# A change to a kernel

A Trainium2 kernel in raw Bass. Each change is traced through the code before it is run; then its result is given, and at the end why.

## The inputs

From the reference program:

~~~python
D_MODEL = 1024
BATCH = 1
SEQ = 1024
DEPTH = 1
GRID_W = 64
CTX_LEN = 256
H_A = 8
KV_A = 2
G_A = H_A // KV_A
DH_A = 64
WINDOW = 128
BLOCK = 128
BAND = BLOCK + 2 * WINDOW
H_B = 8
NOPE_B = 64
ROPE_B = 32
V_B = 64
Q_RANK = 384
KV_RANK = 256
MLA_SCALE = (NOPE_B + ROPE_B) ** -0.5
W_QA = H_A * DH_A
W_KA = KV_A * DH_A
W_VA = KV_A * DH_A
IN_WIDTHS = (W_QA, W_KA, W_VA, Q_RANK, KV_RANK, ROPE_B)
IN_DIM = sum(IN_WIDTHS)
SPLIT_POINTS = tuple(int(v) for v in np.cumsum(IN_WIDTHS)[:-1])
MIX_DIM = H_A * DH_A + H_B * V_B
N_EXPERTS = 16
CAP_FACTOR = 2
D_FF = 512
ROPE_BASE = 10000.0
EPS = 1e-6
CHUNK = 64
GDN_HEADS = 4
GDN_DK = 128
GDN_DV = 128
GDN_CONV = 4
ATT_HEADS = 8
ATT_DH = 64
ATT_BAND = 9
REL_CLIP = 128
D_FF_2 = 2816
FFN_CONV = 3
KEY_A = GDN_HEADS * GDN_DK
VAL_A = GDN_HEADS * GDN_DV
WIDTH_B = ATT_HEADS * ATT_DH
IN_SIZES = (KEY_A, KEY_A, VAL_A, VAL_A, GDN_HEADS, GDN_HEADS,
            WIDTH_B, WIDTH_B, WIDTH_B, D_MODEL, D_MODEL)
D_IN = sum(IN_SIZES)
def setup_inputs(seed=0):
    out = dict(first_inputs(seed))
    for name, value in second_inputs(seed + 1).items():
        if name != "x":
            out[name + "_2"] = value
    return out
def setup_inputs(seed=0):
    import zlib
    import numpy as np
    out = dict(_drawn_inputs(seed))
    spreads = {}
    factors = {'ctx': 2.696,
     'b_mod': 6.66,
     'norm_attn': 8.0,
     'norm_ffn': 6.896,
     'sink': 8.0,
     'q_norm': 8.0,
     'kv_norm': 8.0,
     'w_q_up': 2.856,
     'norm_mix_w_2': 4.714,
     'gdn_norm_w_2': 7.558,
     'norm_ffn_w_2': 13.36,
     'conv_ffn_b_2': 14.256,
     'norm_final_w_2': 7.48,
     'rel_bias_2': 3.419}
    for name, (base, spread) in spreads.items():
        noise = np.random.default_rng([zlib.crc32(name.encode()), seed]).standard_normal(out[name].shape)
        drawn = base * np.exp(spread * noise) if base else spread * noise
        out[name] = __import__('jax').numpy.asarray(drawn.astype(out[name].dtype))
    for name, factor in factors.items():
        out[name] = (out[name] * factor).astype(out[name].dtype)
    return out
~~~

## The kernel

This version passes the check below. Parts that the changes do not touch are left out, as marked.

~~~python
import numpy as np
import concourse.bass as bass
from concourse import mybir
F32 = mybir.dt.float32
BF16 = mybir.dt.bfloat16
U32 = mybir.dt.uint32
I32 = mybir.dt.int32
ALU = mybir.AluOpType
ACT = mybir.ActivationFunctionType
AX = mybir.AxisListType
P = 128
D = 1024
KD = D // P
SEQ, CTX = 1024, 256
NT, NC = SEQ // P, CTX // P
NK = NT + NC
BANK = 512
# ... lines 18 to 20 left out
HB, NOPE, ROPE, VB_ = 8, 64, 32, 64
# ... lines 22 to 24 left out
W_Q, W_K, W_V, W_CKV, W_KR, W_CQ = 0, 512, 640, 768, 1024, 1056
W_IN = 1440
NE, CAP, FF = 16, 128, 512
KF = FF // P
GH, GDK = 4, 128
CHUNK = 64
HS, DS = 8, 64
LEAD = 512
# ... lines 33 to 35 left out
    def __init__(self, eng, sem):
        self.eng, self.sem, self.n = eng, sem, 0
# ... lines 38 to 46 left out
    def __init__(self, nc):
        self.nc = nc
        self.ps = nc.alloc_psum_tensor("banks", [P, 8 * BANK], F32)
        self.base = -(-nc.sbuf_base // 64) * 64
        self.words = (nc.sbuf_usable_end - self.base) // 32 * 8
        self.mine = []
    def sem(self, name):
        self.mine.append(self.nc.alloc_semaphore(name))
        return self.mine[-1]
# ... lines 56 to 61 left out
    def area(self, name, at, *shape, dtype=F32, parts=P):
        n = int(np.prod(shape)) * (2 if dtype == BF16 else 4) // 4
        assert at + n <= self.words, (name, at, n, self.words)
        return self.nc.alloc_sbuf_tensor_at(name, [parts, *shape], dtype, offset=self.base + 4 * at)
    def bank(self, b, n=BANK):
        return self.ps[:, BANK * b:BANK * b + n]
# ... lines 68 to 82 left out
        def _(act):
            for i in range(0, len(groups), 2):
                pieces, target, scale, shift = groups[i]
                act.wait_ge(tp, i + 1)
                src = c.ps[0:target.shape[0], BANK * (i % 8):BANK * (i % 8) + P * len(pieces)]
                nc.scalar.activation(target, src, ACT.Identity, scale=1.0 if scale is None else scale,
                                     bias=0.0 if shift is None else shift).then_inc(by_act, 1)
# ... lines 90 to 104 left out
        last = nc.tensor.matmul(out[32 * (q % 4):32 * (q % 4) + 32, :], silu[:, q, :], w[:, q, :], start=q < 4, stop=q >= 4, skip_group_check=True)
# ... lines 106 to 109 left out
    cleared, silu, sums, copied, columns, link, scales = (c.sem(f"mod_{s}") for s in ("cleared", "silu", "sums", "copied", "columns", "link", "scales"))
    squared, rooted, inverted, normed, turned, by_act, by_dve = (
        c.sem(f"rows_{s}") for s in ("squared", "rooted", "inverted", "normed", "turned", "by_act", "by_dve"))
# ... lines 113 to 191 left out
def project_in(c, k, d, x, junk, slab, part):
# ... lines 193 to 195 left out
    mm, vec, copied, sq, scaled, sd, rs, link, turn = (c.sem(f"in_{s}") for s in
                                                       ("product", "rotated", "copied", "squares", "scaled", "root", "recip", "banks", "link"))
    squared, rooted, inverted, normed, turned, by_act, by_dve = (
        c.sem(f"late_rows_{s}") for s in ("squared", "rooted", "inverted", "normed", "turned", "by_act", "by_dve"))
    SET = 4 * BANK
# ... lines 201 to 318 left out
            def turned_out(slot):
                i = 2 * slot + 1
                dve.wait_ge(turned, i + 1)
                scale, shift = factors(i)
                nc.vector.tensor_scalar(target(i), bank_of(i), scale, shift, ALU.mult, ALU.add).then_inc(by_dve, 1)
# ... lines 324 to 363 left out
            def turned_out(slot):
                i = 2 * slot
                act.wait_ge(turned, i + 1)
                scale, shift = factors(i)
                nc.scalar.activation(target(i), bank_of(i), ACT.Identity, scale=scale, bias=shift).then_inc(by_act, 1)
# ... lines 369 to 401 left out
def project_up(c, k, d, which):
    nc = c.nc
    mm, act_done, vec, kr, link = (c.sem(f"up{which}_{s}") for s in ("product", "copied", "rotated", "shared", "link"))
# ... lines 405 to 458 left out
            def _(pool):
                src = k.kr_key[:, :, :].unsqueeze(2).to_broadcast([P, NK, HB, ROPE])
                for t in range(n):
                    nc.gpsimd.tensor_copy(k.b_tok[:, t, :, NOPE:QKB], src[:, t]).then_inc(kr, 1)
                pool.wait_ge(kr, n)
class Pair:
    def __init__(self, q, keys, values, out, masks=(), sink=None, bias=None):
        self.q, self.keys, self.values, self.out = q, keys, values, out
        self.masks, self.sink, self.bias = masks, sink, bias
        self.tiles = len(values[0])
def attend_pairs(c, k, name, pairs, bufs, bias_in=None, before=None):
    nc = c.nc
    scored, apart, negmax, exped, sunk, inverted, evened, turned, out_act, out_dve, mixed, taken, link = (
        c.sem(f"{name}_{s}") for s in ("scored", "apart", "negmax", "exped", "sunk", "inverted", "evened", "turned", "out_act", "out_dve",
                                       "mixed", "taken", "link"))
    prob, probT, col, pre = bufs
    n = len(pairs)
    TURN, SET = 6, 3
# ... lines 477 to 487 left out
    def scores(u, e, a, m):
        at = SET * BANK * (u % 2) + e * second(u) + a
        return c.ps[:, at:at + m]
    def both(u):
        at = SET * BANK * (u % 2)
# ... lines 493 to 503 left out
    def product(v):
        return c.bank(TURN + use_of_product[v] % 2, P)
    def turn_bank(g, m):
        at = BANK * (TURN + use_of_piece[g] % 2)
        return c.ps[:, at:at + m]
# ... lines 509 to 511 left out
    with nc.Block(no_gpsimd_drain=True) as block:
# ... lines 513 to 515 left out
        def _(pe):
            def turn(s, part):
# ... lines 518 to 526 left out
            for s in range(-2, n + 1):
                u = s + 2
                if u < n:
# ... lines 530 to 533 left out
                    for e, a, key in pair.keys:
# ... lines 535 to 538 left out
                        last = nc.tensor.matmul(scores(u, e, a, m), pair.q[e], key, start=bank not in begun, stop=True,
                                                skip_group_check=True)
# ... lines 541 to 544 left out
                    for e, a, mask in pair.masks:
                        last = nc.tensor.matmul(scores(u, e, a, P), k.ident_bf[:, :], mask, start=False, stop=True,
                                                skip_group_check=True)
# ... lines 548 to 550 left out
                if s >= 1:
# ... lines 552 to 559 left out
                    tiles = pairs[v].tiles
# ... lines 561 to 577 left out
        def _(dve):
            step = Chain(dve, link)
            def inverse(v):
                st = col[:, v % 4]
# ... lines 582 to 586 left out
            for s in range(-2, n + 1):
                u = s + 2
                if u < n:
                    pair, st = pairs[u], col[:, u % 4]
                    dve.wait_ge(scored, u + 1)
                    if u >= 4:
                        dve.wait_ge(evened, 2 * (u - 3))
                    if pre is None:
                        step(nc.vector.reduce_max(st[:, 0, :], both(u), AX.X, negate=True))
                        step(nc.vector.scalar_tensor_tensor(st[:, 1, :], pair.sink, -1.0, st[:, 0, :], ALU.mult, ALU.min))
                        nc.vector.tensor_tensor(st[:, 3, :], pair.sink, st[:, 1, :], ALU.add).then_inc(negmax, 1)
                    else:
                        if u == 0:
                            dve.wait_ge(bias_in, 16)
                        if u >= 2:
                            dve.wait_ge(exped, 2 * (u - 1))
                        m = P * pair.tiles
                        for e in range(2):
                            step.put(nc.vector.tensor_tensor_reduce(out=pre[:, u % 2, e, 0:m], in0=scores(u, e, 0, m), in1=pair.bias[e],
                                                                    scale=1.0, scalar=NEG, op0=ALU.add, op1=ALU.max,
                                                                    accum_out=st[:, 0, e:e + 1]))
                        step.wait()
                        nc.vector.tensor_scalar(st[:, 1, :], st[:, 0, :], -1.0, None, ALU.mult).then_inc(negmax, 1)
# ... lines 610 to 613 left out
                if s >= 1:
                    v = s - 1
                    dve.wait_ge(mixed, v + 1)
                    nc.vector.tensor_copy(pairs[v].out, product(v)).then_inc(taken, 1)
# ... lines 618 to 620 left out
        def _(pool):
            for s, pair in enumerate(pairs):
                m = P * pair.tiles
                pool.wait_ge(inverted, s + 1)
                for e in range(2):
                    nc.gpsimd.tensor_tensor(prob[:, s % 3, e, 0:m], prob[:, s % 3, e, 0:m], col[:, s % 4, 0, e:e + 1].to_broadcast([P, m]),
                                            ALU.mult).then_inc(evened, 1)
        @block.scalar
        def _(act):
            for s in range(-2, n):
                if s >= 0:
                    piece_out(act, s, 0, lambda o, i: nc.scalar.activation(o, i, ACT.Identity), out_act)
                u = s + 2
                if u < n:
                    pair, st = pairs[u], col[:, u % 4]
                    act.wait_ge(negmax, u + 1)
                    if pair.sink is not None:
                        nc.scalar.activation(st[:, 4, :], st[:, 3, :], ACT.Exp).then_inc(sunk, 1)
                    if u >= 3:
                        act.wait_ge(turned, of_pair[u - 3][-1] + 1)
                    m = P * pair.tiles
# ... lines 642 to 770 stand in the diff
    F = k.F
    x_all, later_x = c.area("x_all", F, 4, D), c.area("x_later", F + 36096, 6, D)
    k.hT = c.area("hT", F + 10240, KD, SEQ)
    k.hcT = c.area("hcT", F + 18432, KD, CTX)
    k.w_in = [c.area(f"w_in{i}", F + 20480 + 4096 * i, KD, n) for i, n in enumerate((512, 512, W_IN - 1024))]
    k.junk = k.tmp
    k.w_in_in = [c.sem(f"w_in_in{i}") for i in range(3)]
    k.w_out_in = [c.kept_sem(f"w_out_in{i}") for i in range(2)]
    k.late_in = c.sem("late_constants_in")
    k.tile_in = [c.kept_sem(f"tile_in{t}") for t in range(NK)]
    k.up_in = {"q": c.sem("w_q_up_in"), "kv": c.sem("w_kv_up_in")}
    first_rows(c, k, d, x_all, later_x, c.area("wmod_ring", F + 32000, 3, KD, BANK), c.area("mod_parts", F + 44288, 4, BANK))
    k.qk_tok = c.area("qk_tok", F, NK, 640)
    k.lat_tok = c.area("lat_tok", F + 33024, NK, 640)
    k.kr_key = c.area("kr_key", F + 6400, NK, ROPE)
    k.v_a = c.area("v_a", F + 6720, NK, 128)
    k.raw = c.area("raw", F + 8000, 2, 928)
    k.lstat = c.area("lstat", F + 9856, 3, NK, 2)
# ... lines 789 to 810 left out
    k.OT = c.area("OT", F + 38832, KD, SEQ)
    bufs = (c.area("prob", F + 30464, 3, 2, 5 * P), c.area("probT", F + 34304, 2, 10 * P), c.area("softmax_columns", F + 36864, 4, 5, 2), None)
# ... lines 813 to 816 left out
    for j in range(4):
        for qt in range(NT):
# ... lines 819 to 822 left out
            if m == 3 * P:
                keys = [(0, 2 * BANK // 2, band[0][:, 2 * P:3 * P]), (1, CTX, band[1]), (0, 0, ctx[0]), (1, P, ctx[1][:, P:CTX]),
                        (0, CTX, band[0][:, 0:2 * P]), (1, 0, ctx[1][:, 0:P])]
            else:
                keys = [(0, 0, ctx[0]), (1, 0, ctx[1]), (0, CTX, band[0]), (1, CTX, band[1])]
            masks = []
            for e in range(2):
                if lo < qt:
                    masks.append((e, CTX, k.mask_prev[:, :]))
                if hi > qt:
                    masks.append((e, CTX + P * (hi - lo), k.mask_next[:, :]))
            tiles = [0, 1] + [NC + t for t in range(lo, hi + 1)]
            pairs.append(Pair([k.qT_a[64 * e:64 * e + 64, j, P * qt:P * qt + P] for e in range(2)], keys,
                              [[k.v_a[:, t, 64 * e:64 * e + 64] for t in tiles] for e in range(2)],
                              k.OT[:, j, P * qt:P * qt + P], masks,
                              k.sink[:, :].rearrange("p (e j) -> p j e", e=2)[:, j, :]))
    attend_pairs(c, k, "window", pairs, bufs, before=up_weights)
    k.b_tok = c.area("b_tok", F + 6720, NK, HB, QKB)
    k.qT_b = c.area("qT_b", F + 30464, HB, SEQ, parts=QKB)
    project_up(c, k, d, "q")
    groups = [([k.b_tok[:, t, h, :] for t in g(t0)], k.qT_b[:, h, P * t0:P * t0 + BANK], QKB ** -0.5, None)
              for t0 in (0, 4) for h in range(HB)]
    transpose_groups(c, "turn_qb", groups, k.ident)
    k.v_b = c.area("v_b", F + 14400, NK, 512)
    project_up(c, k, d, "kv")
    k.kT_b = c.area("kT_b", F + 19520, HB, NK * P, parts=QKB)
# ... lines 849 to 862 stand in the diff
        c.sem(f"mix_{s}") for s in ("product", "gated", "summed", "squared", "rooted", "inverted", "normed", "turned", "h_by_act", "h_by_dve",
                                    "logits"))
    shifted, exped, soft, lists, ranked, listed, link = (
        c.sem(f"route_{s}") for s in ("shifted", "exped", "soft", "lists", "ranked", "listed", "link"))
    xn_out, y_out, router_in = [c.sem(f"xn_out{i}") for i in range(4)], c.sem("x1_out"), c.sem("router_in")
    x1, xn, h2T, junk, stat = k.x1, k.xn, k.h2T, k.junk, k.stat
    aff, affT, vals, idxs, idxf, rev, cols, sel = k.route
    wg, wu, wd = k.expert_w
    rated, rows_out = c.sem("route_rated"), c.sem("route_rows_out")
    slab_in, slab_summed, slab_out, gate_made, gate_out = (c.sem(f"gate_f_{s}") for s in ("slab_in", "summed", "copied", "made", "out"))
# ... lines 873 to 875 left out
    with nc.Block(no_gpsimd_drain=True) as block:
        @block.sync
        def _(sp):
            for t in range(NT):
                sp.dma_start(x1[:, t, :], d["x"][0, P * t:P * t + P, :]).then_inc(k.tile_in[t], 16)
            sp.dma_start(k.w_out[1][:, :, :], d["w_out"][1]).then_inc(k.w_out_in[1], 16)
# ... lines 882 to 906 left out
        def _(pe):
            def mix(half, t):
                i = NT * half + t
                if i >= 4:
                    pe.wait_ge(gated, i - 3)
                for q in range(KD):
                    last = nc.tensor.matmul(c.bank(i % 4), k.OT[:, q, P * t:P * t + P], k.w_out[half][:, q, :], start=q == 0, stop=q == KD - 1)
                last.then_inc(product, 1)
            def turn(t):
                pe.wait_ge(normed, t + 1)
                if t:
                    pe.wait_ge(h_by_act, t)
                    pe.wait_ge(h_by_dve, t)
                for q in range(KD):
                    last = nc.tensor.transpose(c.ps[:, 4 * BANK + P * q:4 * BANK + P * q + P], xn[:, t % 4, P * q:P * q + P], k.ident[:, :])
                last.then_inc(turned, 1)
# ... lines 923 to 933 left out
            def pick(t):
                pe.wait_ge(rows_out, t + 1)
                nc.tensor.matmul(c.bank(6 + t // 4)[:, NE * (t % 4):NE * (t % 4) + NE], k.rated[:, t % 2, :], k.pick16[:, :], start=True, stop=True,
                                 skip_group_check=True).then_inc(logits, 1)
# ... lines 938 to 969 left out
        def _(act):
            def turned_out(t):
                act.wait_ge(turned, t + 1)
                if t >= 2:
                    act.wait_ge(rated, t - 1)
                for q in range(4):
                    last = nc.scalar.activation(h2T[:, t % 2, q, :], c.ps[:, 4 * BANK + P * q:4 * BANK + P * q + P], ACT.Identity,
                                                scale=k.scale_f[:, q:q + 1], bias=k.mod[:, 16 + q, 0:1])
                last.then_inc(h_by_act, 1)
            def exponents(b):
                act.wait_ge(shifted, b + 1)
                a = aff[:, :, 32 * b:32 * b + NE]
                nc.scalar.activation(a, a, ACT.Exp).then_inc(exped, 1)
# ... lines 983 to 1005 left out
            for i in range(2):
                act.wait_ge(slab_summed, i + 1)
                nc.scalar.activation(k.gate_part[i][:, :], c.bank(i), ACT.Identity).then_inc(slab_out, 1)
            for i in range(2):
                act.wait_ge(gate_made, i + 1)
                nc.scalar.activation(k.gate_f[:, BANK * i:BANK * i + BANK], c.bank(2 + i), ACT.Identity).then_inc(gate_out, 1)
        @block.vector
        def _(dve):
            step = Chain(dve, link)
            def mixed(half, t):
# ... lines 1016 to 1021 left out
                if i >= 2:
                    dve.wait_ge(summed, i - 1)
                nc.vector.tensor_tensor(tmp, c.bank(i % 4), k.gate_a[:, at], ALU.mult).then_inc(gated, 1)
                dve.wait_ge(gated, i + 1)
                nc.vector.tensor_tensor(x1[:, t, at], tmp, x1[:, t, at], ALU.add).then_inc(summed, 1)
            def turned_out(t):
# ... lines 1028 to 1034 left out
            def normed_tile(t):
                dve.wait_ge(rooted, t + 1)
                nc.vector.reciprocal(stat[:, 2, t:t + 1], stat[:, 1, t:t + 1]).then_inc(inverted, 1)
                dve.wait_ge(inverted, t + 1)
# ... lines 1039 to 1042 left out
            def soften(b, part):
                a, s = aff[:, :, 32 * b:32 * b + NE], cols[:, :, 4 * b:4 * b + 4]
                wide = lambda x: x.unsqueeze(2).to_broadcast([P, 4, NE])
                if part == 0:
                    dve.wait_ge(logits, 4 * b + 4)
                    if b == 0:
                        dve.wait_ge(rows_out, 5)
                    lg = c.bank(6 + b)[:, 0:4 * NE].rearrange("p (t e) -> p t e", e=NE)
                    step(nc.vector.reduce_max(s[:, 0, :], lg, AX.X))
                    nc.vector.tensor_tensor(a, lg, wide(s[:, 0, :]), ALU.subtract).then_inc(shifted, 1)
                else:
                    dve.wait_ge(exped, b + 1)
# ... lines 1055 to 1063 stand in the diff
                if t:
                    turned_out(t - 1)
                if t < NT:
                    normed_tile(t)
                if t == 6:
                    soften(0, 0)
                if t == 7:
                    soften(0, 1)
# ... lines 1072 to 1075 left out
            for r in range(NR):
                top = vals[:, 8 * r:8 * r + 8]
                step(nc.vector.max(top, affT[:, :]))
                step.put(nc.vector.max_index(idxs[:, 8 * r:8 * r + 8], top, affT[:, :]))
                if r < NR - 1:
                    step(nc.vector.match_replace(affT[:, :], top, affT[:, :], -1.0))
# ... lines 1082 to 1104 left out
        def _(sp):
            sp.dma_start(k.norm_rows[:, :], d["norm_final"]).then_inc(k.norm_rows_in, 16)
            for e in range(3, NE):
                sp.wait_ge(s["hidden"], e - 2)
                sp.dma_start(wg[e % 3][:, :, :], d["w_gate"][e]).then_inc(k.wg_in[e % 3], 16)
                sp.dma_start(wu[e % 3][:, :, :], d["w_up"][e]).then_inc(k.wg_in[e % 3], 16)
                sp.wait_ge(s["down"], e - 2)
                sp.dma_start(wd[e % 3][:, :, :], d["w_down"][e]).then_inc(k.wd_in[e % 3], 16)
# ... lines 1113 to 1225 left out
def between_blocks(c, k, d, loads, x, xw, junk, stat, hT, w_z, w_ba, ring, ring_in):
    nc = c.nc
    squared, weighed, weighed_sq, rooted, inverted, scaled, passed, rooted2, inverted2, normed, turned, by_act, by_dve = (
# ... lines 1229 to 1231 left out
    with nc.Block(no_gpsimd_drain=True) as block:
# ... lines 1233 to 1250 left out
        def _(act):
# ... lines 1252 to 1257 left out
            def turned_out(g):
                act.wait_ge(turned, g + 1)
                for q in range(4):
                    last = nc.scalar.activation(hT[:, q, 2 * P * g:2 * P * g + 2 * P], turned_at(g, q), ACT.Identity, scale=k.norm_mix[:, q:q + 1])
                last.then_inc(by_act, 1)
# ... lines 1263 to 1280 left out
        def _(dve):
# ... lines 1282 to 1299 left out
            def turned_out(g):
                dve.wait_ge(turned, g + 1)
                if g == 0:
                    dve.wait_ge(k.second_in, 16 * len(loads))
                for q in range(4, KD):
                    last = nc.vector.tensor_scalar(hT[:, q, 2 * P * g:2 * P * g + 2 * P], turned_at(g, q), k.norm_mix[:, q:q + 1], None, ALU.mult)
                last.then_inc(by_dve, 1)
# ... lines 1307 to 1330 left out
    nc, F = c.nc, k.F
# ... lines 1332 to 1334 left out
    at = F + 23552
# ... lines 1336 to 1367 left out
    def __init__(self, c, k, hT, ring, stage, qkT, d, last_kept):
        self.c, self.k, self.hT, self.ring, self.stage, self.qkT, self.d = c, k, hT, ring, stage, qkT, d
        self.kept = last_kept
        self.product, self.copied = c.sem("side_product"), c.sem("side_copied")
        self.w_in, self.stored = [c.sem(f"side_w_in{i}") for i in range(2)], [c.sem(f"side_stored{i}") for i in range(2)]
        self.loaded = c.sem("side_loaded")
        self.n, self.out, self.points, self.sent, self.fetched = 0, 0, {}, 0, 0
    def plan(self, points):
        at = max(self.points.values(), default=0)
# ... lines 1377 to 1419 left out
    product, copied, weighed, stored = (c.sem(f"z_{s}") for s in ("product", "copied", "weighed", "stored"))
    with nc.Block(no_gpsimd_drain=True) as block:
        @block.sync
        def _(sp):
            sp.dma_start(w_v[:, :, :], d["w_vb"]).then_inc(k.w_v_in, 16)
            for t in range(NT):
                sp.wait_ge(weighed, t + 1)
                sp.dma_start(k.z_dram[t], z[:, t]).then_inc(stored, 16)
            sp.wait_ge(stored, 16 * NT)
# ... lines 1429 to 1472 left out
def delta_features(c, k, d, hT, w, w_in, qv, kT, v_tile, acc, u, sq, T, T3, S, part, rows, w_v):
    nc = c.nc
    rows_out, picked = c.sem("feat_rows_out"), c.sem("feat_picked")
    made, w_summed, first_out, corner_out, combined, tapped, conv, ready, squared, summed = (
        c.sem(f"feat_{s}") for s in ("product", "w_summed", "first_out", "corner_out", "combined", "tapped", "convolved", "ready", "squared",
                                     "summed"))
# ... lines 1479 to 1481 left out
    BANK_OF = {1: 0, 6: 1, 7: 2, 2: 0, 5: 3, 3: 4, 4: 5}
# ... lines 1483 to 1492 left out
        flat, at = qv[:, :, :, :, :].rearrange("p h t r n -> p (h t r n)"), 2 * P * (NT * h + t0) - CHUNK
        last = 2 * P * (NT * h + NT - 1) + CHUNK
# ... lines 1495 to 1499 left out
    def product(f, m):
        return c.bank(BANK_OF[m])
# ... lines 1502 to 1507 left out
        at = (2 * f + g) * K + K - 1 - j
# ... lines 1509 to 1511 left out
        def _(sp):
            for f in range(2, N):
                sp.wait_ge(made, 7 * (f - 1))
                sp.dma_start(w[f % 2][:, :, :], d["w_feat"][f]).then_inc(w_in[f % 2], 16)
# ... lines 1516 to 1639 left out
def delta_tokens(c, k, d, hT, w_v, v, qv, kT, v_tile, kd, kbg, vb, rows, fill):
    nc = c.nc
    rows_link = c.sem("first_rows_link")
    linear, exped, logged, gated, sums, exponents, scaled = (c.sem(f"gates_{s}") for s in ("linear", "exp", "log", "gate", "sums", "exponents",
                                                                                          "scaled"))
    copied, turned, used, stored, link = (c.sem(f"tokens_{s}") for s in ("copied", "turned", "used", "stored", "link"))
    product = k.v_made
    G = k.gates
    T = NT * GH
    by_token = lambda x: x.rearrange("p (t h) -> p t h", h=GH)
    col = lambda r, t: G[:, r, GH * t:GH * t + GH].unsqueeze(2).to_broadcast([P, GH, P])
# ... lines 1651 to 1654 left out
        def _(sp):
            for f in range(2):
                fill.load_weights(sp, f)
            for t in range(NT):
                sp.wait_ge(copied, t + 1)
                sp.dma_start(k.v_dram[t], v[:, t, :]).then_inc(stored, 16)
            sp.wait_ge(stored, 16 * NT)
# ... lines 1662 to 1689 left out
        def _(pool):
            step = Chain(pool, rows_link)
            pool.wait_ge(exponents, 1)
            decay_rows(nc, k, step, *rows, 0)
            decay_rows(nc, k, step, *rows, 1)
# ... lines 1695 to 1753 left out
    col = lambda r: g[:, r, GH * t:GH * t + GH].unsqueeze(2).to_broadcast([P, GH, CHUNK])
# ... lines 1755 to 1759 left out
def delta_inverse(c, k, qv, kT, kbg, vb, PT, w, fill, gates_turned):
    nc = c.nc
    spread, made, exps, exps_q, paired, at, placed, masked, one, base, t1, t1_out, z, sub, fin, uv_out, wt_out, link = (
        c.sem(f"inv_{s}") for s in ("spread", "made", "decay", "decay_q", "paired", "rows", "placed", "masked", "first", "base", "t1", "t1_out",
                                    "z", "sub", "final", "uv_out", "wt_out", "link"))
    gtri, gK, gQ, EK, EQ, LT, Lm, U, X, T = w
    LV, RING, C = 6, 4, CHUNK
    W = GH * C
    def bank(t, b, n=W):
        return c.bank(3 * (t % 2) + b, n)
# ... lines 1770 to 1785 left out
        def _(sp):
            for r in range(2):
                sp.dma_start(k.gates[C * r:C * r + C, G_IN, :], k.gates[C - C * r:2 * C - C * r, G_Q, :]).then_inc(gates_turned, 16)
            for f in range(5):
                fill.load_weights(sp, f + 2)
                fill.store(sp, f)
# ... lines 1792 to 1932 left out
    wq, us, ku, st, sg, ot, link = (c.sem(f"scan_{s}") for s in ("wq", "u", "ku", "state", "decayed", "out", "link"))
# ... lines 1934 to 1937 left out
        def _(sp):
            for t in range(NT):
                for r in range(2):
                    sp.dma_start(z[CHUNK * r:CHUNK * r + CHUNK, t], k.z_dram[t, CHUNK - CHUNK * r:2 * CHUNK - CHUNK * r]).then_inc(k.z_in, 16)
            fill.load_weights(sp, 7)
            fill.store(sp, 5)
# ... lines 1944 to 1964 left out
        def _(act):
            fill.copy_out(act, ("scan", N - 1))
# ... lines 1967 to 1994 left out
def gated_norm(c, k, o, z, tmp, cols, oaT, loads, fill):
    nc = c.nc
    sums, rooted, link, made, turned, out = (c.sem(f"gnorm_{s}") for s in ("sums", "root", "link", "made", "turned", "out"))
    T = NT * GH
# ... lines 1999 to 2001 left out
        def _(sp):
            for i in range(2):
                sp.wait_ge(fill.stored[i], 16 * 3)
            for f in range(6):
                sp.dma_start(fill.qkT[:, f, :], k.qk_dram[f]).then_inc(fill.loaded, 16)
            for dst, src, s in loads:
                sp.dma_start(dst, src).then_inc(s, 16)
# ... lines 2009 to 2046 left out
def mix_branches(c, k, d, hT, aT, bT, big, small, S, T, Ta, Tb, part, pr, sig, w_o, x, slot, xn, norm_row, stat, junk, hT3, ffn_w0):
    nc = c.nc
    G, N = 8, 16
    s_in = [c.sem(f"branch_s_in{i}") for i in range(2)]
    made, rows_summed, w_summed, first_out, corner_out, combined, opened, scaled, mixed = (
        c.sem(f"branch_{s}") for s in ("product", "rows_summed", "w_summed", "first_out", "corner_out", "combined", "opened", "scaled", "mixed"))
    w_o_in, row_in = [c.sem(f"w_out_2_in{i}") for i in range(2)], c.sem("norm_row_in")
    product_o, summed, squared, rooted, inverted, normed, turned, by_act, by_dve, stored = (
        c.sem(f"x3_{s}") for s in ("product", "summed", "squared", "rooted", "inverted", "normed", "turned", "by_act", "by_dve", "stored"))
    H = BANK
    BANK_OF = {1: 0, 6: 1, 7: 2, 2: 0, 5: 3, 3: 4, 4: 5}
# ... lines 2058 to 2081 left out
    def product(g, m):
        return c.bank((6 * g + BANK_OF[m]) % 8)
# ... lines 2084 to 2141 left out
            def turn(t):
                pe.wait_ge(normed, t + 1)
                if t:
                    pe.wait_ge(by_act, t)
                    pe.wait_ge(by_dve, t)
                for q in range(KD):
                    last = nc.tensor.transpose(c.ps[:, 4 * BANK + P * q:4 * BANK + P * q + P], xn[:, t % 4, P * q:P * q + P], k.ident[:, :])
                last.then_inc(turned, 1)
# ... lines 2150 to 2191 left out
            def turned_out(t):
                act.wait_ge(turned, t + 1)
                nc.scalar.activation(hT3[:, 0:4, P * t:P * t + P], c.bank(4).rearrange("p (q n) -> p q n", q=4), ACT.Identity).then_inc(by_act, 1)
# ... lines 2195 to 2251 left out
            def turned_out(t):
                dve.wait_ge(turned, t + 1)
                nc.vector.tensor_copy(hT3[:, 4:8, P * t:P * t + P], c.bank(5).rearrange("p (q n) -> p q n", q=4)).then_inc(by_dve, 1)
# ... lines 2255 to 2298 left out
def ffn_up(c, k, d, hT, w, actT, acc, u, T, S, part, down):
# ... lines 2300 to 2302 left out
        c.sem(f"ffn_{s}") for s in ("product", "rows_summed", "w_summed", "first_out", "corner_out", "combined", "tapped", "convolved",
                                    "silu", "done"))
# ... lines 2305 to 2309 left out
    BANK_OF = {1: 0, 6: 1, 7: 2, 2: 0, 5: 3, 3: 4, 4: 5}
# ... lines 2311 to 2315 left out
    def product(f, m):
        return c.bank((6 * f + BANK_OF[m]) % 8)
# ... lines 2318 to 2447 left out
    used, a_summed, b_summed, made, added, squared, meaned, rooted, inverted, scaled, stored = (
        c.sem(f"down_{s}") for s in ("used", "a_summed", "b_summed", "product", "added", "squared", "mean", "root", "inverse", "scaled",
                                     "stored"))
# ... lines 2451 to 2462 left out
        left, _, right, _, _ = PRODUCTS[s // N]
# ... lines 2464 to 2493 left out
        def _(pool):
            for i, s in enumerate(with_sum):
                (one, two), op, _, _, _ = PRODUCTS[s // N]
                if i >= 4:
                    wait_used(pool, with_sum[i - 4])
                nc.gpsimd.tensor_tensor(sums[:, i % 4, :], one(s % N), two(s % N), op).then_inc(a_summed, 1)
# ... lines 2500 to 2596 left out
    at = [k.F2]
# ... lines 2598 to 2628 left out
    top = c.words - NT * D
# ... lines 2630 to 2652 left out
    B, W = M + 8192, M + 28672
# ... lines 2654 to 2662 left out
    bias = c.area("band_bias", M + 16384, HS, 5 * P)
# ... lines 2664 to 2668 left out
        def _(pe):
            pe.wait_ge(fill.loaded, 16 * 6)
            pe.wait_ge(h_in[0], 16 * NT)
    c.recycle()
    obT = c.area("obT", c.words - 8192, 4, SEQ)
    bufs = (c.area("band_prob", M + 8192, 3, 2, 5 * P), c.area("band_probT", M + 21504, 2, 10 * P), c.area("band_cols", M + 24064, 4, 5, 2),
            c.area("band_pre", M + 24448, 2, 2, 5 * P))
    pairs = []
    for i in range(HS // 2):
        for qt in range(NT):
# ... lines 2679 to 2706 left out
    acc, u = c.area("ffn_acc", M, 2, SEQ), c.area("ffn_u", M + 2048, 2, SEQ)
# ... lines 2708 to 2868 left out
~~~

## The check

Each version is built for the chip and then run in the instruction-level simulator with its race detector on. The run must end, and the outputs must be finite and agree with the reference within bounds. A version can fail by a data race, a semaphore race, a deadlock, NaN or inf, wrong values, a read of memory that it has not written, or a refusal by the build. The simulator fills memory that was never written with NaN and refuses most reads of bytes that still belong to an earlier tile.

## Change 1, to the kernel above

~~~diff
--- before.py
+++ after.py
@@ -642,129 +642,178 @@
                     for e in range(2):
                         nc.scalar.activation(prob[:, u % 3, e, 0:m], scores(u, e, 0, m) if pre is None else pre[:, u % 2, e, 0:m],
                                              ACT.Exp, bias=st[:, 1, e:e + 1], accum_out=st[:, 2, e:e + 1]).then_inc(exped, 1)
-def attend_latent(c, k, name, heads, bufs, before=None):
+class Query:
+    def __init__(self, q, keys, values, out):
+        self.q, self.keys, self.values, self.out = q, keys, values, out
+def attend_by_keys(c, k, name, units, bufs, before=None):
     nc = c.nc
-    scored, negmax, exped, evened, turned, out_act, out_dve, mixed, taken, link = (
-        c.sem(f"{name}_{s}") for s in ("scored", "negmax", "exped", "evened", "turned", "out_act", "out_dve", "mixed", "taken", "link"))
-    prob, probT, col = bufs
-    n, W, HALF = 2 * len(heads), NK * P, NK // 2
-    TURN = 5
-    def scores(u):
-        return c.ps[:, W * (u % 2):W * (u % 2) + W]
-    def cuts(u):
-        at = W * (u % 2)
-        edges = [at] + [b for b in range(0, 8 * BANK, BANK) if at < b < at + W] + [at + W]
-        cuts = [(a - at, b - at) for a, b in zip(edges, edges[1:])]
-        return (cuts[:2], cuts[2:]) if u % 2 == 0 else (cuts[1:], cuts[:1])
-    def product(p):
-        return c.bank(7, P)
-    PART = ((0, 4), (4, 4), (8, 2))
-    def turn_bank(u, i):
-        at = BANK * (TURN + (3 * u + i) % 2)
-        return c.ps[:, at:at + P * PART[i][1]]
-    def turned_out(eng, u, i):
-        if i == 1:
-            eng.wait_ge(out_dve, u + 1)
-        else:
-            eng.wait_ge(out_act, 2 * u + (1 if i == 0 else 2))
-    def place(u, i):
-        a, m = PART[i]
-        return probT[:, (u // 2) % 2, u % 2, P * a:P * (a + m)]
+    scored, evicted, maxed, turned, negmax, spread, shifted, exped, summed, mixed, totalled, inverted, spread_back, taken = (
+        c.sem(f"{name}_{s}") for s in ("scored", "evicted", "maxed", "turned", "negmax", "spread", "shifted", "exped", "summed", "mixed",
+                                       "totalled", "inverted", "spread_back", "taken"))
+    ready, taken_one = c.sem(f"{name}_ones_set"), c.sem(f"{name}_inverse_out")
+    prob, acc, top, col = bufs
+    n, QB, LAG = len(units), 2 * P, 14
+    END = NK * n + LAG + 5
+    half = lambda x: x.rearrange("p (e m) -> p e m", e=2)
+    def score_bank(g):
+        return c.bank(g % 4)
+    def tile(u, j):
+        return prob[:, u % 2, j, :]
+    def tiles(u, i):
+        return prob[:, u % 2, 2 * i:2 * i + 2, :]
+    def product(u):
+        return c.bank(6 + u % 2)
     with nc.Block(no_gpsimd_drain=True) as block:
-        if before is not None:
-            block.sync(before)
+        @block.sync
+        def _(sp):
+            before(sp, scored)
         @block.tensor
         def _(pe):
-            def turn(u, i):
-                g = 3 * u + i
-                if g >= 2:
-                    turned_out(pe, (g - 2) // 3, (g - 2) % 3)
-                a, m = PART[i]
-                for j in range(m):
-                    last = nc.tensor.transpose(turn_bank(u, i)[:, P * j:P * j + P], prob[:, u % 3, P * (a + j):P * (a + j) + P],
-                                               k.ident[:, :])
+            def score(u, j):
+                g = NK * u + j
+                if g >= 4:
+                    pe.wait_ge(evicted, g - 3)
+                for e in range(2):
+                    last = nc.tensor.matmul(score_bank(g)[:, QB * e:QB * e + QB], units[u].keys[e][:, P * j:P * j + P], units[u].q[e],
+                                            start=True, stop=True, skip_group_check=True)
+                last.then_inc(scored, 1)
+            def turn(u):
+                pe.wait_ge(maxed, 5 * u + 5)
+                if u:
+                    pe.wait_ge(negmax, u)
+                for i in range(4):
+                    last = nc.tensor.transpose(c.bank(4)[:, P * i:P * i + P], top[:, 0, P * i:P * i + P], k.ident[:, :])
                 last.then_inc(turned, 1)
-            def mix(p, half):
-                out = product(p)
-                if half == 0:
-                    for u in (2 * p, 2 * p + 1):
-                        turned_out(pe, u, 1)
-                        turned_out(pe, u, 2)
-                    if p:
-                        pe.wait_ge(taken, p)
-                for j in range(HALF * half, HALF * half + HALF):
+            def spread_max(u):
+                pe.wait_ge(negmax, u + 1)
+                if u:
+                    pe.wait_ge(shifted, 5 * u)
+                for i in range(4):
+                    last = nc.tensor.transpose(c.bank(5)[:, P * i:P * i + P], col[:, u % 2, 0, i:i + 1].to_broadcast([P, P]), k.ident[:, :])
+                last.then_inc(spread, 1)
+            def mix(u, j):
+                pe.wait_ge(exped, 5 * u + j // 2 + 1)
+                if j == 0 and u >= 2:
+                    pe.wait_ge(taken, u - 1)
+                for e in range(2):
+                    last = nc.tensor.matmul(product(u)[64 * e:64 * e + 64, 0:QB], units[u].values[e][j], tile(u, j)[:, QB * e:QB * e + QB],
+                                            start=j == 0, stop=j == NK - 1, skip_group_check=True)
+                last.then_inc(mixed, 1)
+            def total(u):
+                pe.wait_ge(summed, 5 * u + 5)
+                if u == 0:
+                    pe.wait_ge(ready, 1)
+                for i in range(4):
+                    last = nc.tensor.matmul(product(u)[:, QB + i:QB + i + 1], acc[:, u % 2, 0, P * i:P * i + P], k.one[:, :],
+                                            start=True, stop=True, skip_group_check=True)
+                last.then_inc(totalled, 1)
+            def spread_inverse(u):
+                pe.wait_ge(inverted, u + 1)
+                for j in range(2):
                     for e in range(2):
-                        last = nc.tensor.matmul(out[64 * e:64 * e + 64, :], heads[p].values[e][j],
-                                                probT[:, p % 2, e, P * j:P * j + P], start=j == 0, stop=j == NK - 1,
-                                                skip_group_check=True)
-                if half == 1:
-                    last.then_inc(mixed, 1)
-            def score(u, part):
-                for a, b in cuts(u)[part]:
-                    last = nc.tensor.matmul(scores(u)[:, a:b], heads[u // 2].q[u % 2], heads[u // 2].keys[u % 2][:, a:b],
-                                            start=True, stop=True, skip_group_check=True)
-                return last
-            for s in range(-2, n + 2):
-                u = s + 2
+                        last = nc.tensor.matmul(product(u)[64 * e:64 * e + 64, QB + P * j:QB + P * j + P],
+                                                col[:, u % 2, 1, 2 * e + j:2 * e + j + 1].to_broadcast([P, 64]), k.ident[:, :],
+                                                start=True, stop=True, skip_group_check=True)
+                last.then_inc(spread_back, 1)
+            for g in range(END):
+                u, j = divmod(g, NK)
                 if u < n:
-                    if u >= 2:
-                        pe.wait_ge(exped, u - 1)
-                    score(u, 0)
-                if 0 <= s < n:
-                    pe.wait_ge(evened, s + 1)
-                    turn(s, 0)
-                if u < n:
-                    if u:
-                        pe.wait_ge(exped, u)
-                    score(u, 1).then_inc(scored, 1)
-                if 0 <= s < n:
-                    turn(s, 1)
-                if s >= 2:
-                    mix(s // 2 - 1, s % 2)
-                if 0 <= s < n:
-                    turn(s, 2)
+                    score(u, j)
+                if j == 0 and 1 <= u <= n:
+                    turn(u - 1)
+                if j == 1 and 1 <= u <= n:
+                    spread_max(u - 1)
+                if 0 <= g - LAG < NK * n:
+                    mix(*divmod(g - LAG, NK))
+                v, i = divmod(g - LAG - NK, NK)
+                if i == 1 and 0 <= v < n:
+                    total(v)
+                if i == 3 and 0 <= v < n:
+                    spread_inverse(v)
         @block.vector
         def _(dve):
-            step = Chain(dve, link)
-            for s in range(-2, n + 2):
-                u = s + 2
-                if 0 <= u - 1 < n:
-                    st = col[:, (u - 1) // 2 % 4, :, (u - 1) % 2:(u - 1) % 2 + 1]
-                    dve.wait_ge(exped, u)
-                    step(nc.vector.reciprocal(st[:, 2, :], st[:, 1, :]))
-                    nc.vector.tensor_scalar(prob[:, (u - 1) % 3, :], prob[:, (u - 1) % 3, :], st[:, 2, :], None, ALU.mult).then_inc(evened, 1)
-                if u < n:
-                    st = col[:, (u // 2) % 4]
-                    dve.wait_ge(scored, u + 1)
-                    nc.vector.reduce_max(st[:, 0, u % 2:u % 2 + 1], scores(u), AX.X, negate=True).then_inc(negmax, 1)
-                if 0 <= s < n:
-                    dve.wait_ge(turned, 3 * s + 2)
-                    if s >= 4:
-                        dve.wait_ge(mixed, s // 2 - 1)
-                    nc.vector.tensor_copy(place(s, 1), turn_bank(s, 1)).then_inc(out_dve, 1)
-                if s >= 3 and s % 2 == 1:
-                    p = s // 2 - 1
-                    dve.wait_ge(mixed, p + 1)
-                    nc.vector.tensor_copy(heads[p].out, product(p)).then_inc(taken, 1)
+            nc.vector.memset(k.one[:, :], 1.0).then_inc(ready, 1)
+            def highest(u, i):
+                dve.wait_ge(evicted, NK * u + 2 * i + 2)
+                if i == 1:
+                    if u:
+                        dve.wait_ge(turned, u)
+                    nc.vector.tensor_tensor(top[:, :, :], tiles(u, 0), tiles(u, 1), ALU.max).then_inc(maxed, 1)
+                else:
+                    dve.wait_ge(maxed, 5 * u + i - 1)
+                    nc.vector.tensor_tensor(top[:, :, :], top[:, :, :], tiles(u, i), ALU.max).then_inc(maxed, 1)
+                if i == 4:
+                    dve.wait_ge(maxed, 5 * u + 4)
+                    nc.vector.tensor_tensor(top[:, 0, :], top[:, 0, :], top[:, 1, :], ALU.max).then_inc(maxed, 1)
+            def highest_of(u):
+                dve.wait_ge(turned, u + 1)
+                if u >= 2:
+                    dve.wait_ge(spread, u - 1)
+                nc.vector.reduce_max(col[:, u % 2, 0, :], c.bank(4).rearrange("p (i m) -> p i m", i=4), AX.X, negate=True).then_inc(negmax, 1)
+            def shift(u, i):
+                if i == 0:
+                    dve.wait_ge(spread, u + 1)
+                if i < 2:
+                    dve.wait_ge(maxed, 5 * u + 1)
+                nc.vector.tensor_tensor(tiles(u, i), tiles(u, i), c.bank(5).unsqueeze(1).to_broadcast([P, 2, 2 * QB]), ALU.add).then_inc(shifted, 1)
+            def invert(u):
+                dve.wait_ge(totalled, u + 1)
+                if u >= 2:
+                    dve.wait_ge(spread_back, u - 1)
+                nc.vector.reciprocal(col[:, u % 2, 1, :], product(u)[:, QB:QB + 4]).then_inc(inverted, 1)
+            def take(u):
+                dve.wait_ge(spread_back, u + 1)
+                dve.wait_ge(mixed, NK * u + NK)
+                nc.vector.tensor_copy(k.inverse[:, :], product(u)[:, QB:2 * QB]).then_inc(taken_one, 1)
+                dve.wait_ge(taken_one, u + 1)
+                nc.vector.tensor_tensor(units[u].out, product(u)[:, 0:QB], k.inverse[:, :], ALU.mult).then_inc(taken, 1)
+            for g in range(END):
+                u, j = divmod(g, NK)
+                if j == 0 and 1 <= u <= n:
+                    highest_of(u - 1)
+                if 1 <= u <= n and j % 2:
+                    shift(u - 1, j // 2)
+                if u < n and j % 2 and j > 1:
+                    highest(u, j // 2)
+                v, i = divmod(g - LAG - NK, NK)
+                if i == 2 and 0 <= v < n:
+                    invert(v)
+                if i == 4 and 0 <= v < n:
+                    take(v)
+        @block.gpsimd
+        def _(pool):
+            for u in range(n):
+                for i in range(1, 5):
+                    pool.wait_ge(exped, 5 * u + i + 1)
+                    if i == 1:
+                        if u >= 2:
+                            pool.wait_ge(totalled, u - 1)
+                        nc.gpsimd.tensor_tensor(acc[:, u % 2], tiles(u, 0), tiles(u, 1), ALU.add).then_inc(summed, 1)
+                    else:
+                        pool.wait_ge(summed, 5 * u + i - 1)
+                        nc.gpsimd.tensor_tensor(acc[:, u % 2], acc[:, u % 2], tiles(u, i), ALU.add).then_inc(summed, 1)
+                pool.wait_ge(summed, 5 * u + 4)
+                nc.gpsimd.tensor_tensor(acc[:, u % 2, 0, :], acc[:, u % 2, 0, :], acc[:, u % 2, 1, :], ALU.add).then_inc(summed, 1)
         @block.scalar
         def _(act):
-            for s in range(-2, n):
-                if s >= 0:
-                    act.wait_ge(turned, 3 * s + 1)
-                    if s >= 4:
-                        act.wait_ge(mixed, s // 2 - 1)
-                    nc.scalar.activation(place(s, 0), turn_bank(s, 0), ACT.Identity).then_inc(out_act, 1)
-                u = s + 2
+            def evict(u, j):
+                g = NK * u + j
+                act.wait_ge(scored, g + 1)
+                if u >= 2:
+                    act.wait_ge(mixed, NK * (u - 2) + j + 1)
+                    act.wait_ge(summed, 5 * (u - 2) + max(j // 2, 1))
+                nc.scalar.activation(tile(u, j), score_bank(g), ACT.Identity).then_inc(evicted, 1)
+            def exponents(u, i):
+                act.wait_ge(shifted, 5 * u + i + 1)
+                nc.scalar.activation(tiles(u, i), tiles(u, i), ACT.Exp).then_inc(exped, 1)
+            for g in range(END):
+                u, j = divmod(g, NK)
                 if u < n:
-                    st = col[:, (u // 2) % 4]
-                    act.wait_ge(negmax, u + 1)
-                    if u >= 3:
-                        act.wait_ge(turned, 3 * (u - 3) + 3)
-                    nc.scalar.activation(prob[:, u % 3, :], scores(u), ACT.Exp, bias=st[:, 0, u % 2:u % 2 + 1],
-                                         accum_out=st[:, 1, u % 2:u % 2 + 1]).then_inc(exped, 1)
-                if s >= 0:
-                    act.wait_ge(turned, 3 * s + 3)
-                    nc.scalar.activation(place(s, 2), turn_bank(s, 2), ACT.Identity).then_inc(out_act, 1)
+                    evict(u, j)
+                if j % 2 == 0:
+                    v, i = (u - 1, j // 2 - 1) if j else (u - 2, 4)
+                    if 0 <= v < n:
+                        exponents(v, i)
 def first_attention(c, k, d, upto=99):
     nc = c.nc
     g = lambda t: list(range(t, t + 4))
@@ -849,14 +898,17 @@
     groups = [([k.b_tok[:, t, h, :] for t in ts], k.kT_b[:, h, P * ts[0]:P * ts[0] + P * len(ts)], None, None)
               for ts in ([0, 1, 2, 3], [4, 5, 6, 7], [8, 9]) for h in range(HB)]
     transpose_groups(c, "turn_kb", groups, k.ident)
-    bufs = (c.area("prob_b", F + 5440, 3, NK * P), c.area("probT_b", F + 9280, 2, 2, NK * P), c.area("softmax_columns_b", F, 4, 3, 2))
-    heads = [Pair([k.qT_b[:, 2 * i + e, P * qt:P * qt + P] for e in range(2)], [k.kT_b[:, 2 * i + e, :] for e in range(2)],
-                  [[k.v_b[:, t, 64 * (2 * i + e):64 * (2 * i + e) + 64] for t in range(NK)] for e in range(2)],
-                  k.OT[:, 4 + i, P * qt:P * qt + P]) for i in range(HB // 2) for qt in range(NT)]
-    k.w_out = [c.area("w_out0", F + 1024, KD, BANK), c.area("w_out1", F + 5120, KD, BANK)]
-    def out_weights(sp):
+    k.one, k.inverse = c.area("one", F, 1), c.area("inverse", F + 64, 2 * P)
+    bufs = (c.area("prob_b", F + 320, 2, NK, 4 * P), c.area("prob_sums", F + 10560, 2, 2, 4 * P), c.area("highest", F + 12608, 2, 4 * P),
+            c.area("softmax_columns_b", F + 8, 2, 2, 4))
+    units = [Query([k.qT_b[:, 2 * i + e, 2 * P * qb:2 * P * qb + 2 * P] for e in range(2)], [k.kT_b[:, 2 * i + e, :] for e in range(2)],
+                   [[k.v_b[:, t, 64 * (2 * i + e):64 * (2 * i + e) + 64] for t in range(NK)] for e in range(2)],
+                   k.OT[:, 4 + i, 2 * P * qb:2 * P * qb + 2 * P]) for i in range(HB // 2) for qb in range(NT // 2)]
+    k.w_out = [c.area("w_out0", F + 19520, KD, BANK), c.area("w_out1", F + 5120, KD, BANK)]
+    def out_weights(sp, scored):
+        sp.wait_ge(scored, NK * len(units) // 2)
         sp.dma_start(k.w_out[0][:, :, :], d["w_out"][0]).then_inc(k.w_out_in[0], 16)
-    attend_latent(c, k, "latent", heads, bufs, before=out_weights)
+    attend_by_keys(c, k, "latent", units, bufs, before=out_weights)
 def mix_and_route(c, k, d):
     nc = c.nc
     product, gated, summed, squared, rooted, inverted, normed, turned, h_by_act, h_by_dve, logits = (
@@ -1055,9 +1107,9 @@
                     step(nc.vector.reduce_sum(s[:, 1, :], a, AX.X))
                     step(nc.vector.reciprocal(s[:, 1, :], s[:, 1, :]))
                     nc.vector.tensor_tensor(a, a, wide(s[:, 1, :]), ALU.mult).then_inc(soft, 1)
-            step(nc.vector.memset(aff[:, :, :], 0.0))
             for t in range(NT):
                 mixed(0, t)
+            step(nc.vector.memset(aff[:, :, :], 0.0))
             for t in range(NT + 1):
                 if t < NT:
                     mixed(1, t)
~~~

### Trace

1. The diff, in order.
 - `attend_latent` is replaced by `Query` and `attend_by_keys`: keys now lie on partitions, with banks 0-3 for scores, 4 for turned maxima, 5 for the spread maximum and 6-7 for products, and 16 semaphores named `latent_*`.
 - In `first_attention` there are new areas `one`, `inverse`, `prob_b`, `prob_sums`, `highest` and `softmax_columns_b`. Units cover 256 queries. `w_out0` moves from F+1024 to F+19520, and its load waits on `scored`.
 - In `mix_and_route` the memset of `aff` moves after the `mixed(0, t)` loop.

2. Addresses, in words from F.
 - `one` 0-1, columns 8-24, `inverse` 64-320, `prob_b` 320-10560 (2*10*512).
 - `prob_sums` 10560-12608, `highest` 12608-13632, `v_b` 14400-19520.
 - `kT_b` 19520-29760, `qT_b` 30464-38656, `OT` from 38832.
 - No operand of the block overlaps another, except `w_out0` 19520-23616, which lies on `kT_b`. The earlier tenants of 0-14400 (`qk_tok`, `kr_key`, `b_tok`) have their last printed reader in `turn_kb` or before.

3. Does the `w_out0` load overwrite keys in use? It spans 4096 words: heads 0, 1, 2 (1280 each) and 256 columns of head 3. Units run with `i` outermost and four `qb` each, so units 0-7 use heads 0-3. `sp.wait_ge(scored, NK * len(units) // 2)` is 10*16//2 = 80, which is the last score of unit 7. Matmuls complete in program order on the TensorEngine, as the Trainium skill's tensor page states, so both matmuls of every earlier score have read their keys. Closed.

4. Layout. A score has out [128 keys, 256 queries] for each `e`, at columns 256*e. `top` block i is e = i//2, half i%2. Its transpose puts queries on partitions, and the reduce gives `col[:,u%2,0,i]`, negated. Transposing the broadcast column gives bank 5 [key, query] = -max of the query, and adding it to each tile is right. `total` gives the query's sum at column 256+i. `spread_inverse` takes index `2 * e + j`, the same order, and fills 64 partitions for each `e`. `take` multiplies a [128,256] product by a [128,256] inverse into a [128,256] slice of `OT`. The scale is already in `qT_b`. The values agree.

5. Counts for maxima. `highest` runs at j = 3, 5, 7, 9. At i=1 it waits for evicted 10u+4 (tiles 0-3) and makes maxed 5u+1. At i=2 it waits for 5u+1, at i=3 for 5u+2, at i=4 for 5u+3, and the fold waits for 5u+4 and makes 5u+5. `turn` waits for 5u+5. `top` is rewritten only after `turned` >= u, which covers the transposes of unit u-1. All same-engine read-after-write pairs carry a wait.

6. Banks 0-5. `score` at g waits for evicted g-3, which is the copy of g-4, the last user of that bank. Bank 4: `turn(u)` waits for negmax u. Bank 5: `spread_max(u)` waits for shifted 5u, all five shifts of unit u-1. The readers wait for `scored`, `turned` and `spread`. No collision remains there.

7. Banks 6-7. Do the `start=True` matmuls of `total` destroy products? Unit u's mixes end at g = 10u+23 and `total` comes at 10u+25; start clears bits, not data, and nothing accumulates there afterwards. The two `e` groups lie in different quadrants. `invert` waits for `totalled`; `spread_inverse`, which overwrites the sums, waits for `inverted`; `take` waits for `spread_back`; `mix(u+2, 0)` waits for taken u+1. Each turn of the bank is ordered.

8. Tile reuse. `evict(u,j)` writes the slot of u-2 after mixed 10(u-2)+j+1 and summed 5(u-2)+max(j//2,1). Pool reads pairs 0 and 1 at its first sum and pair i at sum i, so these match. Pool rewrites `acc[:, u % 2]` after totalled u-1, which is unit u-2. `col` rows wait for spread u-1 and spread_back u-1. These close too.

9. `k.inverse` has one slot. Its copy in `take(u+1)` follows spread_back u+2, issued at g = 10u+37, after the PE passed `taken` u+1 in `mix(u+2, 0)` at 10u+34. For the last, `take(15)`, there is no mix of unit 16. Is the write then unordered against the read in `take(14)` at g=168? `shift(15,4)` at g=169 and `invert(15)` stand between on the same in-order queue. The mixes awaited at g=178 depend on that shift through `exped`. The earlier read is therefore past.

10. Deadlock, middle unit u=5 handled from g=60. PE 60 scores on evicted 57, then turns on maxed 30, which DVE makes at its trip 59 from evicted 60, and ACT reaches that from scored 60. DVE 60 makes negmax 6; PE 61 spreads before it mixes; DVE 61 shifts; ACT 62 exponentiates; PE 64 mixes tile 0. ACT `evict(6,0)` at 60 needs mixed 41, made at PE 54. `take(5)` at 78 precedes its need at PE 84. Every need points to an earlier trip or an earlier line of the same trip.

11. Ends. END = 160+19 = 179. The last exponent (15,4) comes at g=170, the last mix at 173, total 175, invert 176, spread 177, take 178. All occur. Pool's last sum is awaited by `total(15)` at 80, so the undrained Pool leaves nothing pending.

12. Operands. Pool touches SBUF only. Each DVE instruction has at most one PSUM input, and `c.bank(5)` broadcast with step 0 is an input only. PE outputs start at partitions 0 or 64. The step-0 stationary operand in `spread_max` and `spread_inverse` is new in the printed lines; the Trainium skill does not prohibit it, and acceptance by the builder is not visible here. `k.one` is set before `ready`, awaited by the first `total`.

13. `aff` memset. It now follows `mixed(0, 7)`. The wait inside `mixed` is left out, but its multiply reads the product bank, so half 0's matmuls should be finished and a share of `w_out0` bytes would be safe. `soften` first writes `aff` at t=6, later on DVE. The addresses of `x1`, `xn`, `k.route` and the prefetched weights against 19520-23616 are left out, as is the semaphore total.

14. No printed line fails. The riskiest new access is the `w_out0` load onto live `kT_b` bytes, closed by `sp.wait_ge(scored, NK * len(units) // 2)`. The residual doubt is that region's later tenants and the step-0 weights. The forecast is a pass.

Verdict before the run: it passes the check (chance of passing: 77 in 100).

### Result

The version passed the check. It also gave the right result on a Trainium2 chip.

## Why change 1 passed

A near version failed with a data race:

~~~text
RaceCondition: Single-core race (core 0)
WRITE(highest_4201) without proper synchronization with prior op READ(v_b_3896) which is PE instruction #1671, but this WRITE is only synchronized with PE instructions through #1668.
Prior Instruction I-4264 :  PE Matmult wait:S[latent_exped]>=1 out=[dt.float32@banks_set+3072:[[4096, 64], [1, 256]]] in=[dt.float32@prob_b_4199_set:[[10240, 128], [1, 256]], dt.float32@v_b_3896_set:[[5120, 128], [1, 64]]] start_tensor_calc=True stop_tensor_calc=False tile_size=(128, 64) tile_position=(0, 0) 
[cut]
~~~

From that version to this one:

~~~diff
--- before.py
+++ after.py
@@ -683,5 +683,5 @@
                     pe.wait_ge(negmax, u)
                 for i in range(4):
-                    last = nc.tensor.transpose(c.bank(4)[:, P * i:P * i + P], top[:, u % 2, 0, P * i:P * i + P], k.ident[:, :])
+                    last = nc.tensor.transpose(c.bank(4)[:, P * i:P * i + P], top[:, 0, P * i:P * i + P], k.ident[:, :])
                 last.then_inc(turned, 1)
             def spread_max(u):
@@ -737,13 +737,13 @@
                 dve.wait_ge(evicted, NK * u + 2 * i + 2)
                 if i == 1:
-                    if u >= 2:
-                        dve.wait_ge(turned, u - 1)
-                    nc.vector.tensor_tensor(top[:, u % 2], tiles(u, 0), tiles(u, 1), ALU.max).then_inc(maxed, 1)
+                    if u:
+                        dve.wait_ge(turned, u)
+                    nc.vector.tensor_tensor(top[:, :, :], tiles(u, 0), tiles(u, 1), ALU.max).then_inc(maxed, 1)
                 else:
                     dve.wait_ge(maxed, 5 * u + i - 1)
-                    nc.vector.tensor_tensor(top[:, u % 2], top[:, u % 2], tiles(u, i), ALU.max).then_inc(maxed, 1)
+                    nc.vector.tensor_tensor(top[:, :, :], top[:, :, :], tiles(u, i), ALU.max).then_inc(maxed, 1)
                 if i == 4:
                     dve.wait_ge(maxed, 5 * u + 4)
-                    nc.vector.tensor_tensor(top[:, u % 2, 0, :], top[:, u % 2, 0, :], top[:, u % 2, 1, :], ALU.max).then_inc(maxed, 1)
+                    nc.vector.tensor_tensor(top[:, 0, :], top[:, 0, :], top[:, 1, :], ALU.max).then_inc(maxed, 1)
             def highest_of(u):
                 dve.wait_ge(turned, u + 1)
@@ -900,5 +900,5 @@
     transpose_groups(c, "turn_kb", groups, k.ident)
     k.one, k.inverse = c.area("one", F, 1), c.area("inverse", F + 64, 2 * P)
-    bufs = (c.area("prob_b", F + 320, 2, NK, 4 * P), c.area("prob_sums", F + 10560, 2, 2, 4 * P), c.area("highest", F + 12608, 2, 2, 4 * P),
+    bufs = (c.area("prob_b", F + 320, 2, NK, 4 * P), c.area("prob_sums", F + 10560, 2, 2, 4 * P), c.area("highest", F + 12608, 2, 4 * P),
             c.area("softmax_columns_b", F + 8, 2, 2, 4))
     units = [Query([k.qT_b[:, 2 * i + e, 2 * P * qb:2 * P * qb + 2 * P] for e in range(2)], [k.kT_b[:, 2 * i + e, :] for e in range(2)],
~~~

The easiest place to break was `highest`, which lies just below the value tiles. In words from F it starts at 12608. The passing `c.area("highest", F + 12608, 2, 4 * P)` is 1024 words and ends at 13632, 768 words below `v_b` at 14400.

The near version declared `2, 2, 4 * P`, 2048 words, ending at 14656. Its odd-unit slot covered 13632-14656, so the last 256 words of `top[:, u % 2]` fell on tile 0 of `v_b`, heads 0-3.

The message fits. Its read starts `v_b` without an offset (head 0), writes bank 6 (+3072) with start set, and waits `latent_exped>=1`, which is `5 * u + j // 2 + 1` for u=0, j=0: `mix(0, 0)`, e=0. The writer is in `highest`, likely for unit 1; the message does not give its unit. The first write of a unit in `highest` waits for evicted 10u+4, which reaches only the score at g=10u+3, while the previous unit's mix of tile 0 comes at g=10u+4; no other wait there covers that mix. Ordering alone would still have replaced values needed later by units 1-7.

With one slot, `dve.wait_ge(turned, u)` keeps unit u from overwriting maxima before unit u-1's transposes have read them. The deciding rule, that disjoint live data must not share bytes, comes from the code's addresses and the message. The near version on a chip: not run.

The trace in hindsight. Step 2 decided it: "`highest` 12608-13632, `v_b` 14400-19520", both right on recount, and step 5 closed the single slot through `turned`. Step 14 named the `w_out0` load as riskiest; the near version failed at `highest` instead, a place step 2 had already closed. Step 13 rested on left-out lines in `mixed` and on unseen addresses, and step 12 left builder acceptance of the step-0 stationary operand open. The result settles that operand, the semaphore total and the moved memset for the check; the right output on the chip covers this version there as run.

To carry over. When a buffer in a hand-placed layout gains or loses a slot, recompute its end against the next live buffer, and with fewer slots check that the rewrite waits for the previous unit's last reader.
